# A change to a kernel

A Trainium2 kernel in raw Bass. Each change is traced through the code before it is run; then its result is given, and at the end why.

## The inputs

From the reference program:

~~~python
D_MODEL = 1024
BATCH = 1
SEQ = 512
DEPTH = 2
N_EVEN = (DEPTH + 1) // 2
N_ODD = DEPTH // 2
Q_BLOCK = 128
RMS_EPS = 1e-6
NEG_INF = -1e30
FOX_HEADS = 8
FOX_HEAD_DIM = 64
FOX_WIDTH = FOX_HEADS * FOX_HEAD_DIM
FORGET_BIAS_MEAN = 3.0
MLA_HEADS = 8
MLA_NOPE_DIM = 64
MLA_ROPE_DIM = 32
MLA_V_DIM = 64
MLA_Q_RANK = 384
MLA_KV_RANK = 256
ROPE_THETA = 10000.0
EVEN_IN_WIDTH = 3 * FOX_WIDTH + FOX_HEADS + MLA_Q_RANK + MLA_KV_RANK + MLA_ROPE_DIM
EVEN_MIX_WIDTH = FOX_WIDTH + MLA_HEADS * MLA_V_DIM
DIFF_HEADS = 8
DIFF_HEAD_DIM = 64
DIFF_V_DIM = 2 * DIFF_HEAD_DIM
ODD_IN_WIDTH = 4 * DIFF_HEADS * DIFF_HEAD_DIM + DIFF_HEADS * DIFF_V_DIM
ODD_MIX_WIDTH = DIFF_HEADS * DIFF_V_DIM
D_FF = 2816
CONV_WIDTH = 3
DEPTH_2 = 1
N_MIXERS = 2
DN_HEAD_DIM = 128
DN_HEADS = D_MODEL // DN_HEAD_DIM
DN_WIDTH = DN_HEADS * DN_HEAD_DIM
DN_CONV = 4
DN_CHUNK = 64
DN_IN = 4 * DN_WIDTH + 2 * DN_HEADS
SWA_HEAD_DIM = 64
SWA_HEADS = D_MODEL // SWA_HEAD_DIM
WINDOW = 128
def setup_inputs(seed=0):
    out = dict(first_inputs(seed))
    for name, value in second_inputs(seed + 1).items():
        if name != "x":
            out[name + "_2"] = value
    return out
def setup_inputs(seed=0):
    import zlib
    import numpy as np
    out = dict(_drawn_inputs(seed))
    spreads = {}
    factors = {'odd_lambda_k1': 2.72,
     'ffn_conv_b': 3.096,
     'norm_mix_2': 6.371,
     'norm_mlp_2': 18.443,
     'norm_final_2': 8.071,
     'dn_norm_w_2': 23.086}
    for name, (base, spread) in spreads.items():
        noise = np.random.default_rng([zlib.crc32(name.encode()), seed]).standard_normal(out[name].shape)
        drawn = base * np.exp(spread * noise) if base else spread * noise
        out[name] = jnp.asarray(drawn.astype(out[name].dtype))
    for name, factor in factors.items():
        out[name] = (out[name] * factor).astype(out[name].dtype)
    return out
~~~

## The kernel

This version passes the check below. Parts that the changes do not touch are left out, as marked.

~~~python
from contextlib import ExitStack
import numpy as np
import concourse.bass as bass
import concourse.mybir as mybir
F32 = mybir.dt.float32
F32R = mybir.dt.float32r
LOG_EXP = "natural_log_exp_and_others"
ACT = mybir.ActivationFunctionType
ALU = mybir.AluOpType
AX = mybir.AxisListType
P = 128
SEQ, DM = 512, 1024
# ... lines 13 to 99 left out
        before, self.open = dict(self.count), []
# ... lines 101 to 110 left out
def build(nc, dram, known):
    ctx = ExitStack()
    with ctx:
# ... lines 114 to 204 left out
        def pair_tile(e, i):
            o = P * (i * (i + 1) // 2)
            return prob[:, e, o:o + P * (i + 1)]
        def half(e):
            return slice(64 * e, 64 * e + 64)
        def head(u, e):
            return slice(64 * (2 * u + e), 64 * (2 * u + e) + 64)
        def pair_slot(m):
            g, n = m // 4, m % 4
            return (48, 76, 104, 147)[g] + (7, 7, 7, 6)[g] * n if g < 4 else 172 + 3 * (m - 16)
        def pairs_at(t, delay):
            return [m for m in range(32) if pair_slot(m) + delay == t]
        def pair_ends(t, delay):
            return [g for g in range(8) if pair_slot(4 * g + 3) + delay == t]
        def gate_slot(g):
            return (40, 40, 88, 106)[g]
        def even_split_slot(n):
            return 16 * n - 14 if n < 9 else (130, 146, 161, 174, 186)[n - 9]
        def value_unit(name, u):
            return u in (3, 7) if name == "even_in" else name == "odd_in" and u % 3 == 2
        def uq_bank(j):
            return (1, 7, 0)[j % 3]
        def out_bank(name, i, a_):
            return 7 if name == "even_out" and a_ == 2 and peeled(i) else a_
        def part(a):
            return slice(64 * a, 64 * a + 64)
        def token_half(f):
            return slice(256 * f, 256 * f + 256)
        def chunk(n):
            return slice(64 * n, 64 * n + 64)
        def blocks(ap):
            return ap.rearrange("p (n i) -> p n i", n=8)
        def over_free(cols):
            return cols.unsqueeze(2).to_broadcast([P, 8, 64])
        def over_chunks(m):
            return m.unsqueeze(1).to_broadcast([P, 8, 64])
        def chunk_cols(p, n, a, w):
            o = 256 * (n % 2) + 64 * a
            return qkv[:, 4 * p + n // 2, o:o + 64 * w]
        def key(p, e, n):
            return chunk_cols(p, n, 1 + e, 1)
        def query(p, e, n):
            return chunk_cols(p, n, 3 * e, 1)
        def keys(p, n):
            return chunk_cols(p, n, 1, 2)
        def key_query(p, e, n):
            return chunk_cols(p, n, 2 * e, 2)
        def output(p, n):
            return chunk_cols(p, n, 1, 2)
        def value(p, n):
            return qkv[:, 16 + 2 * p + n // 4, P * (n % 4):P * (n % 4) + P]
        def four_values(p, f):
            return qkv[:, 16 + 2 * p + f, :].rearrange("p (n d) -> p n d", n=4)
        def quarters(p):
            return qkv[:, 4 * p:4 * p + 4, :].rearrange("p t (n a i) -> p (t n) a i", n=2, a=4)
        def outputs(p, f):
            return qkv[:, 4 * p + 2 * f:4 * p + 2 * f + 2, :].rearrange("p t (n c) -> p (t n) c", n=2)[:, :, 64:192]
        def home(l):
            w, j = l // 6, l % 6
            kind, e = j // 2, j % 2
            if kind == 2:
                return qkv[:, 16 + 2 * w:18 + 2 * w, :].rearrange("p t (n e i) -> p (t n) e i", n=4, e=2)[:, :, 1 - e]
            return quarters(w)[:, :, (1 + e, 3 * e)[kind]]
        def z_pair(p):
            return (qkv[:, 16:18, :], qkv[:, 18:20, :], y[:, 0:2, :], y[:, 2:4, :])[p]
        def z_tile(l):
            return z_pair(l // 2)[:, l % 2, :]
        def z_half(p, f):
            return z_pair(p)[:, :, 256 * f:256 * f + 256]
        def state_event(p, n, e):
# ... lines 275 to 280 stand in the diff
        def prep_slot(p):
            return 48 * p + (12 if p == 0 else 0)
        def scan_slot(p, n, f):
            return 204 + 3 * (n - 4) + f if p == 3 and n >= 4 else 184 + 5 * n + (0, 2, 4)[f] if p == 3 else 48 * p + 40 + 2 * (3 * n + f)
        def scans_at(t, f):
            return [(p, n) for p in range(4) for n in range(8) if scan_slot(p, n, f) == t]
        def halves_at(t, slots):
# ... lines 288 to 294 stand in the diff
                 (slice(24, 28), 207, 211, (3, 0)), (slice(28, 32), 217, 218, (3, 1))]
        out_begin = ([(u, tl, k) for u in range(2) for tl in range(2) for k in range(6)]
                     + [(u, tl, k) for u in range(2) for tl in range(2) for k in (6, 7)])
        def diff_slot(h, i):
            n = TT - 1 - i
            return ((45, 56, 68, 84, 116, 132, 163, 178)[h] + (3, 3, 4, 4, 4, 4, 3, 3)[h] * n)
        def value_slot(h, i):
            n = TT - 1 - i
            return max(diff_slot(h, i) + 10, 48 * (h // 2 + 1) + 2 + n)
        def diff_tiles(t, delay):
            return [(h, i) for h in range(H) for i in reversed(range(TT)) if diff_slot(h, i) + delay == t]
        def value_tiles(t):
            return [(h, i) for h in range(H) for i in reversed(range(TT)) if value_slot(h, i) == t]
        def heads_at(t, delay):
            return [h for h in range(H) if value_slot(h, 0) + delay == t]
        def head_of(u):
            return 2 * (u // 3) + u % 3
        def qk_unit(h):
            return 3 * (h // 2) + h % 2
        after_out = ("ffn0_up0", "ffn1_up0")
        def looped(name, per):
            return NUNITS[name] // per
        def peels(name):
            return min(3, looped(name, 2))
        @block.sync
        def _(sp):
            def load(name, n, j, s):
                w = WIDTH[name]
                sp.dma_start(raw[s][:, 0:w].unsqueeze(1),
                             dram[name].rearrange("u p c -> p u c")[:, bass.ds(j, 1), :]).then_inc(w_in[s], 16)
            def first_weights(j):
                cols = slice(*PIECES[j])
                ins = sp.dma_start(raw[0][:, cols], dram["even_in"][0, :, cols])
                if j == 2:
                    ins.then_inc(w_in[0], 16)
                else:
                    ins.then_inc(*tick(f"first_loaded{j}", f"in.first{j}", 16))
            def features(k):
                sp.dma_start(x[:, k, :], dram["x"][:, k, :]).then_inc(*tick(f"loaded_x{k}", f"in.x{k}", 16))
            sp.dma_start(vec[:, 0:8], dram["vec"][:, 0:8]).then_inc(*tick("loaded_gain", "in.gain", 16))
            first_weights(0)
            features(0)
            features(1)
            first_weights(1)
            features(2)
            features(3)
            first_weights(2)
            for k in range(4, KT):
                features(k)
            sp.dma_start(raw[1][:, 0:SLOT // 2], dram["even_in"][1, :, 0:SLOT // 2]).then_inc(*tick("second_loaded", "in.second", 16))
            sp.dma_start(raw[1][:, SLOT // 2:], dram["even_in"][1, :, SLOT // 2:]).then_inc(w_in[1], 16)
            sp.dma_start(const[:], dram["const"]).then_inc(*tick("loaded_const", "in.const", 16))
            sp.dma_start(vec[:, 8:], dram["vec"][:, 8:]).then_inc(*tick("loaded_vec", "in.vec", 16))
            for name, units, _w in STREAMS:
                n0 = UNIT0[name]
                if name.startswith("even_") and name != "even_out":
                    for j in range(2 if n0 == 0 else 0, units):
                        n = n0 + j
                        if n >= 2:
                            sp.wait_ge(w_split, n - 1)
                        load(name, n, j, n % 2)
                elif name == "even_out":
                    for j in range(units):
                        if j in (1, 2):
                            g = j - 1
                            sp.wait_ge(*at(f"rope.rotated{g}"))
                            for r in range(4):
                                h = 4 * g + r
                                sp.dma_start(qM[64 * (1 - h % 2):64 * (1 - h % 2) + 32, h, :], sq[32 * r:32 * r + 32, g, :])\
                                    .then_inc(*tick(f"placed{h}", f"rope.placed{h}", 16))
# ... lines 365 to 1105 left out
        def _(act):
# ... lines 1107 to 1499 left out
                        diff_root(h // 2)
                for h in heads_at(t, 9):
                    if h % 2:
                        diff_hi(h - 1)
                for h in heads_at(t, 12):
                    if h % 2:
                        diff_hi(h)
            normed_out("odd_out", False, "ffn1_up0")
            ffn(1)
            act.dma_start(wba[:], dram["wba"]).then_inc(*tick("loaded_wba", "in.wba", 16))
            act.dma_start(dconst[:], dram["dconst"]).then_inc(*tick("loaded_dconst", "in.dconst", 16))
            post_pre("ffn1_down1", True, "ffn_post1", "mix2", "dn_qkv")
            act.wait_ge(*at("in.wba"))
            a(wbaH[:], wba[:], ACT.Copy).then_inc(*tick("dn_gate_act", "dn.wba_hi"))
            act.wait_ge(*at("in.dconst"))
            a(identD[:], ident, ACT.Copy)
            a(maskD[:], dconst[:, 256:320], ACT.Copy).then_inc(*tick("dn_gate_act", "dn.masks"))
            def tap3(l):
                evacuated("dn_qkv", l)
                if l >= 2:
                    act.wait_ge(*at(f"dn.silu{l - 2}"))
                a(y[:, l % 2, :], y[:, 2 + l % 2, :], ACT.Copy, scale=conv_col(3, l)).then_inc(*tick("dn_conv_act", f"dn.tap3.{l}"))
            def silu(l):
                act.wait_ge(*at(f"dn.tap0.{l}"))
                a(home(l), blocks(y[:, l % 2, :]), ACT.Silu).then_inc(*tick("dn_conv_act", f"dn.silu{l}"))
            def silu_z(l):
                evacuated("dn_z", l)
                a(z_tile(l), z_tile(l), ACT.Silu).then_inc(*tick("dn_z_act", f"dn.silu_z{l}"))
            def squares_of(what, p, kind, *clear):
                act.wait_ge(*at(f"dn.silu{6 * p + 2 * kind + 1}"))
                for event in clear:
                    act.wait_ge(*at(event))
                a(sq[:].rearrange("p a (n e i) -> p (a n) e i", n=4, e=2), quarters(p)[:, :, 1:3] if kind == 0 else quarters(p)[:, :, 0:4:3],
                  ACT.Square).then_inc(*tick("dn_sq_act", f"dn.{what}sq{p}"))
            def key_norm(p):
                act.wait_ge(*at(f"dn.ksum{p}"))
                a(lnss[:, p, :], lnss[:, p, :] if p else bank[7][:, 0:8], ACT.Ln, bias=eps)\
                    .then_inc(*tick("dn_scalar_act", f"dn.lnss{p}"))
            def key_exponents(p):
                act.wait_ge(*at(f"dn.exponents{p}"))
                for e in range(2):
                    last = a(key_size[part(1 - e), 8 * p:8 * p + 8], lnss[part(e), p, :], ACT.Exp, scale=0.5)
                last.then_inc(*tick("dn_scalar_act", f"dn.size{p}"))
                a(expo[:, p, 1, :], expo[:, p, 1, :], ACT.Exp).then_inc(*tick("dn_scalar_act", f"dn.expo{p}"))
            def softplus():
                act.wait_ge(*at("dn.z"))
                a(gates_abs, gates_raw, ACT.Abs).then_inc(*tick("dn_gate_act", "dn.abs"))
                nc.scalar.preload_act_table_set(LOG_EXP)
                a(coef, v("a_log", 0, 8), ACT.Exp)
                act.wait_ge(*at("dn.abs"))
                a(gates_abs, gates_abs, ACT.Exp, scale=-1.0).then_inc(*tick("dn_gate_act", "dn.expabs"))
                act.wait_ge(*at("dn.expabs"))
                a(gates_abs, gates_abs, ACT.Ln, bias=1.0).then_inc(*tick("dn_gate_act", "dn.ln"))
            def gates(t):
                if t == 5:
                    act.wait_ge(*at("dn.base"))
                    for e in range(2):
                        last = a(gl[:, e::2, :], bank[6][:, 256 + 32 * e:288 + 32 * e].rearrange("p (q n) -> p q n", q=4), ACT.Exp)
                    last.then_inc(*tick("dn_gate_act", "dn.totals"))
                    a(tok[:, 2, :], tok[:, 1, :], ACT.Exp).then_inc(*tick("dn_gate_act", "dn.egc"))
                    key_exponents(0)
            def gate_rows_out():
                act.wait_ge(*at("dn.rows"))
                act.dma_start(dram["gc_rows"], rowsG[:]).then_inc(*tick("dn_rows_stored", "dn.rows_stored", 16))
            def gate_rows_in(p):
                if p == 1:
                    act.wait_ge(*at("dn.rows_stored"))
                else:
                    act.wait_ge(*at(f"dn.din{p - 1}"))
                for e in range(2):
# ... lines 1570 to 1576 stand in the diff
                    squares_of("q", p, 1, f"dn.ksum{p}", *([f"dn.os{p - 2}.1"] if p >= 2 else []))
                for f in range(2):
                    if t == 11 + 4 * f:
                        act.wait_ge(*at(f"dn.k{p}.{f}"))
                        a(kTok[:, p % 2, 4 * f:4 * f + 4, :], bank[4][:].rearrange("p (n d) -> p n d", n=4), ACT.Copy)\
                            .then_inc(*tick("dn_prep_act", f"dn.kt{p}.{f}"))
            def scan(p, n):
                if n == 0:
                    act.wait_ge(*at(f"dn.expo{p}"))
                act.wait_ge(*at(f"scan.v{p}.{n}"))
                if n < 7:
                    for e in range(2):
                        last = a(vBlk[part(e), e, :], bank[5][part(e), 2 * P:3 * P], ACT.Copy, scale=expo[part(e), p, 1, n:n + 1])
                    last.then_inc(*tick("scan_act", f"scan.vd{p}.{n}"))
                a(vNew[:], bank[5][:, 2 * P:3 * P], ACT.Copy).then_inc(*tick("scan_act", f"scan.vn{p}.{n}"))
            def scan_read(p, n):
                act.wait_ge(*at(f"scan.ws{p}.{n}.1"))
                for e in range(2):
                    rows = part(e)
                    a(output(p, n)[rows, :], bank[5 + e][rows, P * e:P * e + P], ACT.Copy, scale=tok[rows, 2, 8 * p + n:8 * p + n + 1])\
                        .then_inc(*tick("scan_act", f"scan.read{p}.{n}.{e}"))
            def o_squared(p, f):
                act.wait_ge(*at(f"scan.o{p}.{4 * f + 3}"))
                act.wait_ge(*at(f"dn.os2.{f}" if p == 3 else f"dn.qsum{p + 1}"))
                a(sq[:, f, :].rearrange("p (n d) -> p n d", n=4), outputs(p, f), ACT.Square).then_inc(*tick("dn_sq_act", f"dn.osq{p}.{f}"))
            def head_hi(p, f):
                act.wait_ge(*at(f"dn.gated{p}.{f}"))
                a(o_half(oH, p, f), z_half(p, f), ACT.Copy).then_inc(*tick("dn_back_act", f"dn.hi{p}.{f}"))
            hi_early("dn_qkv", 3)
            for l in (0, 1):
                tap3(l)
            for l in (0, 1):
                silu(l)
            squares_of("k", 0, 0)
            for l in (2, 3):
                tap3(l)
            silu(2)
            softplus()
            key_norm(0)
            tap3(4)
            silu(3)
            for t in range(208 + len(out_begin)):
                for p, n in scans_at(t, 0):
                    if n:
                        scan_read(p, n)
                for p, n in scans_at(t, 1):
                    scan(p, n)
                gates(t)
                if t == 10:
                    gate_rows_out()
                for p in range(1, 4):
                    if t == prep_slot(p - 1) + 8:
                        gate_rows_in(p)
# ... lines 1630 to 1636 stand in the diff
                for l in range(8):
# ... lines 1638 to 1647 stand in the diff
                for cols, _, slot, (p, f) in roots:
                    if t == slot:
                        act.wait_ge(*at(f"dn.var{p}.{f}"))
                        if (p, f) != (3, 1):
                            nc.scalar.preload_act_table_set(LOG_EXP)
                        a(o_inv[:, cols], o_inv[:, cols], ACT.Ln, scale=1.0 / P).then_inc(*tick("dn_scalar_act", f"dn.log{p}.{f}"))
                        act.wait_ge(*at(f"dn.log{p}.{f}"))
                        a(o_inv[:, cols], o_inv[:, cols], ACT.Exp, scale=-0.5).then_inc(*tick("dn_scalar_act", f"dn.inverse{p}.{f}"))
                for p, f in halves_at(t - 2, back_at):
                    head_hi(p, f)
                if (t % 16 in (3, 5) and t < 192) or t in (196, 197, 209, 213):
                    u, f = t // 16 + 4, (t % 16 // 5 if t < 208 else t // 213)
                    hi_early(*(("dn_qkv", u) if u < 12 else ("dn_z", u - 12) if u < 16 else ("dn_out", u - 16)), f=f)
                if t == 219:
                    act.wait_ge(*at("dn_out.first_half"))
                    hi_half(UNIT0["dn_out"] + 2, 0)
            for i in ev.loop(act, 2, peel=2):
                for a_ in range(4):
                    if i * 4 + a_ == 0:
                        act.wait_ge(mm_done, TILE0["dn_out"] + 2)
                        hi_half(UNIT0["dn_out"] + 2, 1)
                    if i * 4 + a_ == 1:
                        hi_early("dn_out", 3)
                    if i * 4 + a_ == 6:
                        hi_early("dn_out", 4)
                    tile_out("dn_out", i, a_, "x1")
            hi_early("mlp_up0")
            norm_summed("mlp2")
            hi_early("mlp_up0", 2)
            for g in range(2):
                name = f"mlp_up{g}"
                for i in ev.loop(act, looped(name, 2), peel=int(g == 0)):
                    for s in range(2):
                        hi_next(name, i, s, early=2 * (g == 0))
                        for tl in range(2):
                            c = 2 * s + tl
                            act.wait_ge(*at(f"{name}.mid{c}", i))
                            a(mH[:, bass.ds(i * 4 + c, 1), :], y[:, 4 + c, :].unsqueeze(1), ACT.Copy)\
                                .then_inc(*tick("mlp_act", f"{name}.hi{c}"))
                stream_down(f"mlp_down{g}", ("x0", "x1")[g])
            def final_out(l, f):
                cols = token_half(f)
                act.wait_ge(*at(f"mlp_down2.out{l}.{f}"))
                if (l, f) == (6, 0):
                    act.wait_ge(*at("mlp_down2.ss4"))
                if (l, f) == (7, 0):
                    act.wait_ge(*at("mlp_down2.ss5"))
                a(sq[:, l % 2, cols], x[:, l, cols], ACT.Square).then_inc(*tick("out_act", f"mlp_down2.sq{l}.{f}"))
                a(y[:, l, cols], x[:, l, cols], ACT.Copy, scale=v("final", l)).then_inc(*tick("out_gain_act", f"final.gain{l}.{f}"))
            def out_scaled(t):
                act.wait_ge(*at(f"final.inverse{t // 2}"))
                act.wait_ge(*at(f"out.turned{t}"))
                a(xout[:, t, 0:512], bank[(5, 0)[t % 2]][:], ACT.Copy, scale=stat[:, t:t + 1])\
                    .then_inc(*tick("out_scaled_act", f"out.copied{t}.0"))
            a(small[:, 61:62], eps, ACT.Sqrt)
            for l in range(4, 6):
                hi_early("mlp_down2", l - 3)
                evacuated("mlp_down2", l - 4)
                act.wait_ge(*at(f"mlp_down1.tile{l - 2}.ss"))
                a(sq[:, l % 2, :], x[:, l, :], ACT.Square).then_inc(*tick("out_act", f"mlp_down2.sq{l}"))
                a(y[:, l, :], x[:, l, :], ACT.Copy, scale=v("final", l)).then_inc(*tick("out_gain_act", f"final.gain{l}"))
            hi_early("mlp_down2", 3)
            final_out(6, 0)
            final_out(7, 0)
            half_root("final", 0)
            final_out(6, 1)
            for t in range(2):
                out_scaled(t)
            final_out(7, 1)
# ... lines 1717 to 1723 left out
        def _(dve):
# ... lines 1725 to 2163 left out
            def diff_lo(h):
                dve.wait_ge(*at(f"diff.hi{h}"))
                stt(dL[:, h, :], bank[5][:], lamt[:, 70:71], dH[:, h, :].bitcast(F32), ALU.mult, ALU.subtract)\
                    .then_inc(*tick("diff_dve", f"diff.lo{h}"))
            dve.wait_ge(*at("in.dist"))
            for l in range(4):
                odd_evict(l)
            lo_early("odd_in", 3)
            dve.wait_ge(*at("lam.minus"))
            for t in range(40, 12 * 16 + 32):
                if t % 8 == 0 and t <= 12 * 16:
                    odd_evict(t // 8 - 1)
                for h, i in diff_tiles(t, 4):
                    diff_prob(h, i)
                for h in heads_at(t, 2):
                    diff_mean(h)
                for h in heads_at(t, 6):
                    if h % 2:
                        diff_factors(h // 2)
                        diff_scaled(h - 1)
                        diff_scaled(h)
                for h in heads_at(t, 10):
                    if h % 2:
                        diff_lo(h - 1)
                for h in heads_at(t, 13):
                    if h % 2:
                        diff_lo(h)
                for h, i in diff_tiles(t, 0):
                    diff_biased(h, i)
                if t % 16 in (5, 7) and t < 12 * 16 + 16 and t > 48:
                    lo_half(UNIT0["odd_in"] + t // 16 + 1, t % 16 // 7)
                if t == 12 * 16 + 17:
                    lo_half(UNIT0["odd_out"] + 2, 0)
            normed_out("odd_out", False, "ffn1_up0")
            ffn(1)
            dve.wait_ge(*at("dn.wba_hi"))
            tt(wbaL[:], wba[:], wbaH[:].bitcast(F32), ALU.subtract).then_inc(*tick("dn_gate_dve", "dn.wba"))
            def evicted(l):
                done("dn_qkv", l)
                b = (0, 1, 2, 3, 4, 5)[l] if l < 6 else l % 2
                if l >= 2:
                    dve.wait_ge(*at(f"dn.tap0.{l - 2}"))
                tt(y[:, 2 + l % 2, :], bank[b][:], rinv, ALU.mult).then_inc(evac, 1)
            def taps(ls):
                for tap in (2, 1, 0):
                    for l in ls:
                        d = 3 - tap
                        dve.wait_ge(*at(f"dn.tap{tap + 1}.{l}"))
                        stt(y[:, l % 2, d:], y[:, 2 + l % 2, 0:SEQ - d], conv_col(tap, l), y[:, l % 2, d:],
                            ALU.mult, ALU.add).then_inc(*tick("dn_conv_dve", f"dn.tap{tap}.{l}"))
            def evicted_z(l):
                done("dn_z", l)
                if l in (4, 5):
                    dve.wait_ge(*at(f"dn.silu{18 + l}"))
                tt(z_tile(l), bank[l % 2][:], rinv, ALU.mult).then_inc(evac, 1)
            def tap(l, n):
                d = 3 - n
                dve.wait_ge(*at(f"dn.tap{n + 1}.{l}"))
                stt(y[:, l % 2, d:], y[:, 2 + l % 2, 0:SEQ - d], conv_col(n, l), y[:, l % 2, d:],
                    ALU.mult, ALU.add).then_inc(*tick("dn_conv_dve", f"dn.tap{n}.{l}"))
            def gate_inputs():
                dve.wait_ge(*at("dn.ba"))
                by8 = bank[6][:, 0:64].rearrange("p (n k) -> p k n", k=8)
                tt(gates_raw, by8, v("dt_bias", 0, 8).unsqueeze(2).to_broadcast([P, 8, 8]), ALU.add)\
                    .then_inc(*tick("dn_gate_dve", "dn.z"))
            def gate_logs():
                dve.wait_ge(*at("dn.z"))
                dve.wait_ge(*at("dn.ln"))
                chain(stt(gates_raw, gates_raw, 0.0, gates_abs, ALU.max, ALU.add), "dn_gate_dve", "dn.softplus")
# ... lines 2233 to 2239 stand in the diff
                    quad = [tok[:, m, :].rearrange("p (q n) -> p q n", q=4) for m in (16, 1)]
                    chain(tt(base_k[:, :, 0, :], quad[1], quad[0], ALU.subtract), "dn_gate_dve", "dn.begun")
# ... lines 2242 to 2253 stand in the diff
                dve.wait_ge(*at(f"dn.kk{p}"))
                dve.wait_ge(*at(f"dn.qsum{p - 1}"))
                if p >= 2:
                    dve.wait_ge(*at(f"dn.os{p - 2}.0"))
                chain(tt(blocks(sq[:, 0, :]), blocks(bank[4][:]), over_chunks(eye), ALU.mult), "dn_scalar_dve", f"dn.diag{p}")
                nc.vector.tensor_reduce(lnss[:, p, :], blocks(sq[:, 0, :]), AX.X, ALU.add).then_inc(*tick("dn_scalar_dve", f"dn.ksum{p}"))
            def key_base(p):
                dve.wait_ge(*at(f"dn.lnss{p}"))
                dve.wait_ge(*at("dn.base"))
                tt(shift[:, p, :], lnss[:, p, :], base_k[:, p, 0, :], ALU.add).then_inc(*tick("dn_scalar_dve", f"dn.shift{p}"))
# ... lines 2264 to 2270 stand in the diff
                        .then_inc(*tick("dn_prep_dve", f"dn.din{p}"))
                if t == (1 if p else 2):
                    dve.wait_ge(*at(f"dn.kk{p}"))
                    dve.wait_ge(*at(f"dn.dec{p}"))
                    chain(tt(lt[:], bank[4 if p else 3][:], dec[:], ALU.mult), "dn_prep_dve", f"dn.lt{p}")
                    chain(tt(blocks(yp), blocks(lt[:]), over_chunks(firsts), ALU.mult), "dn_prep_dve", f"dn.first{p}")
                    chain(tt(blocks(yp), over_chunks(eye), blocks(yp), ALU.subtract), "dn_prep_dve", f"dn.y{p}.0")
                    nc.vector.transpose(xT[:], yp).then_inc(*tick("dn_prep_dve", f"dn.x{p}.0"))
                if t == 4:
                    dve.wait_ge(*at(f"dn.qk{p}"))
                    for e in range(2):
                        last = tt(attnBlk[part(e), p % 2, :, part(e)], blocks(bank[2][part(e), :]), blocks(dec[part(e), :]), ALU.mult)
                    last.then_inc(*tick("dn_prep_dve", f"dn.attn{p}"))
                if t == 8:
                    dve.wait_ge(*at(f"dn.qsum{p}"))
                    ts(q_floor[:, 8 * p:8 * p + 8], bank[4][:, 0:8], EPS, EPS * P * P, ALU.add, ALU.mult)\
                        .then_inc(*tick("dn_prep_dve", f"dn.qs{p}"))
                for rnd in range(1, 6):
                    if t == 4 + 4 * rnd:
                        dve.wait_ge(*at(f"dn.lx{p}.{rnd}"))
                        tt(blocks(dec[:]), blocks(bank[2][:]), over_chunks(merges[rnd - 1]), ALU.mult)\
                            .then_inc(*tick("dn_prep_dve", f"dn.t{p}.{rnd}"))
                    if t == 6 + 4 * rnd:
                        dve.wait_ge(*at(f"dn.xx{p}.{rnd}"))
                        dve.wait_ge(*at(f"dn.y{p}.{rnd - 1}"))
                        if rnd < 5:
                            chain(tt(yp, yp, bank[3][:], ALU.subtract), "dn_prep_dve", f"dn.y{p}.{rnd}")
                            nc.vector.transpose(xT[:], yp).then_inc(*tick("dn_prep_dve", f"dn.x{p}.{rnd}"))
                        else:
                            for e in range(2):
                                last = tt(yBlk[part(1 - e), p % 2, :, part(e)], blocks(yp[part(e), :]), blocks(bank[3][part(e), :]), ALU.subtract)
                            last.then_inc(*tick("dn_prep_dve", f"dn.y{p}.{rnd}"))
                for f in range(2):
                    if t == 19 + 4 * f:
                        dve.wait_ge(*at(f"dn.v{p}.{f}"))
                        dve.wait_ge(*at(f"dn.size{p}"))
                        b4 = key_size[:, 8 * p + 4 * f:8 * p + 4 * f + 4].unsqueeze(2).to_broadcast([P, 4, P])
                        tt(four_values(p, f), bank[4][:].rearrange("p (n d) -> p n d", n=4), b4,
                           ALU.mult).then_inc(*tick("dn_prep_dve", f"dn.bv{p}.{f}"))
            def scan_right(p, n):
                if n == 1:
                    dve.wait_ge(*at("dn.minus"))
                for e in range(2):
                    dve.wait_ge(*at(f"scan.ws{p}.{n}.{e}"))
                    rows = part(1 - e)
                    last = stt(R[rows, :], bank[5 + e][rows, P * e:P * e + P], minus_egc[rows, p, n:n + 1], value(p, n)[rows, :], ALU.mult, ALU.add)
                last.then_inc(*tick("scan_dve", f"scan.r{p}.{n}"))
            def scan_state(p, n):
                if n < 7:
                    dve.wait_ge(*at(f"scan.kv{p}.{n}"))
                if n == 0:
                    for e in range(2):
                        nc.vector.tensor_copy(S[:, 2 * p + e, :], bank[7][:, P * e:P * e + P])\
                            .then_inc(*tick("scan_dve", f"scan.state{p}.{n}.{e}"))
                    dve.wait_ge(*at(f"scan.at{p}.{n}"))
                    nc.vector.tensor_copy(output(p, n), bank[6][:, 0:P]).then_inc(*tick("scan_dve", f"scan.o{p}.{n}"))
                    return
                if n == 1:
                    dve.wait_ge(*at("dn.totals"))
                for e in range(2 if n < 7 else 0):
                    h = 2 * p + e
                    dve.wait_ge(*at(state_event(p, n, e)))
                    stt(S[:, h, :], S[:, h, :], gl[:, h, n:n + 1], bank[7][:, P * e:P * e + P], ALU.mult, ALU.add)\
                        .then_inc(*tick("scan_dve", f"scan.state{p}.{n}.{e}"))
                dve.wait_ge(*at(f"scan.read{p}.{n}.1"))
                dve.wait_ge(*at(f"scan.at{p}.{n}"))
                tt(output(p, n), output(p, n), bank[6][:, 0:P], ALU.add).then_inc(*tick("scan_dve", f"scan.o{p}.{n}"))
            def o_summed(p, f):
                dve.wait_ge(*at(f"dn.osq{p}.{f}"))
                o = 8 * p + 4 * f
                nc.vector.tensor_reduce(o_sums[:, o:o + 4], sq[:, f, :].rearrange("p (n d) -> p n d", n=4), AX.X, ALU.add)\
                    .then_inc(*tick("dn_scalar_dve", f"dn.os{p}.{f}"))
            def o_scaled(p, f):
                o = 8 * p + 4 * f
                dve.wait_ge(*at(f"dn.inverse{max(p, 1)}.{f if p == 3 else 1}"))
                tt(outputs(p, f), outputs(p, f), o_inv[:, o:o + 4].unsqueeze(2).to_broadcast([P, 4, P]), ALU.mult)\
                    .then_inc(*tick("dn_back_dve", f"dn.scaled{p}.{f}"))
            def o_gated(p, f):
                dve.wait_ge(*at(f"dn.back{p}.{f}"))
                dve.wait_ge(*at(f"dn.silu_z{2 * p + 1}"))
                turned = bank[4][:].rearrange("p (n e i) -> p e n i", n=4, e=2)
                for e in range(2):
                    z = z_half(p, f)[:, e, :].rearrange("p (n i) -> p n i", n=4)
                    last = stt(z, turned[:, e], v("dn_norm"), z, ALU.mult, ALU.mult)
                last.then_inc(*tick("dn_back_dve", f"dn.gated{p}.{f}"))
            def head_lo(p, f):
                dve.wait_ge(*at(f"dn.hi{p}.{f}"))
                tt(o_half(oL, p, f), z_half(p, f), o_half(oH, p, f).bitcast(F32), ALU.subtract)\
                    .then_inc(*tick("dn_back_dve", f"dn.lo{p}.{f}"))
            for l in (0, 1):
                evicted(l)
            for n in (2, 1, 0):
                for l in (0, 1):
                    tap(l, n)
            for l in (2, 3):
                evicted(l)
            dve.wait_ge(*at("dn.ba_rows"))
            tt(rows16[:], bank[7][0:16, :], rinv[0:16, :], ALU.mult).then_inc(*tick("dn_gate_dve", "dn.ba_scaled"))
            for n in (2, 1, 0):
                tap(2, n)
            lo_early("dn_qkv", 3)
            gate_inputs()
            for n in (2, 1, 0):
                tap(3, n)
            evicted(4)
            gate_logs()
            for t in range(208 + len(out_begin)):
                for p, n in scans_at(t, 0):
                    if n:
                        scan_right(p, n)
                for p, n in scans_at(t, 2):
                    scan_state(p, n)
                gates(t)
                for p in range(4):
                    prep(p, t - prep_slot(p))
# ... lines 2386 to 2400 stand in the diff
                for cols, slot, _, (p, f) in roots:
                    if t == slot:
                        for q in range(cols.start // 8, (cols.stop + 7) // 8):
                            dve.wait_ge(*at(f"dn.qs{q}"))
                        dve.wait_ge(*at(f"dn.os{p}.{f}"))
                        tt(o_inv[:, cols], o_sums[:, cols], q_floor[:, cols], ALU.add).then_inc(*tick("dn_scalar_dve", f"dn.var{p}.{f}"))
                for p, f in halves_at(t, scaled_at):
                    o_scaled(p, f)
                for p, f in halves_at(t - 1, back_at):
                    o_gated(p, f)
                for p, f in halves_at(t - 3, back_at):
                    head_lo(p, f)
                if (t % 16 in (7, 9) and t < 208) or t in (213, 214):
                    u, f = t // 16 + 4, (t % 16 // 9 if t < 208 else t // 214)
                    n = UNIT0["dn_qkv"] + u
                    lo_half(n, f)
                if t == 224:
                    lo_half(UNIT0["dn_out"] + 2, 0)
            clear_sums("dn_out")
            for i in ev.loop(dve, 2, peel=2):
                for a_ in range(4):
                    if i * 4 + a_ == 0:
                        lo_half(UNIT0["dn_out"] + 2, 1)
                    if i * 4 + a_ == 1:
                        lo_early("dn_out", 3)
                    if i * 4 + a_ == 6:
                        lo_early("dn_out", 4)
                    tile_out("dn_out", i, a_, "x1")
            lo_early("mlp_up0")
            inverse_kept("mlp2", "mlp_up0")
            for g in range(2):
                name = f"mlp_up{g}"
                for i in ev.loop(dve, looped(name, 2), peel=int(g == 0)):
                    for s in range(2):
                        lo_next(name, i, s, early=2 * (g == 0))
                        for tl in range(2):
                            c = 2 * s + tl
                            done(name, i * 4 + c)
                            tt(y[:, c, :], bank[c][:], rinv, ALU.mult).then_inc(evac, 1)
                            dve.wait_ge(evac, i * 4 + (c + 1 + TILE0[name]))
                            stt(y[:, 4 + c, :], y[:, c, :], 0.0, y[:, c, :], ALU.max, ALU.mult)\
                                .then_inc(*tick("mlp_dve", f"{name}.mid{c}"))
                            dve.wait_ge(*at(f"{name}.hi{c}", i))
                            t1 = bass.ds(i * 4 + c, 1)
                            tt(mL[:, t1, :], y[:, 4 + c, :].unsqueeze(1), mH[:, t1, :].bitcast(F32), ALU.subtract)\
                                .then_inc(*tick("mlp_dve", f"{name}.lo{c}"))
                stream_down(f"mlp_down{g}", ("x0", "x1")[g])
            def final_half(l, f):
                cols = token_half(f)
                if f:
                    done("mlp_down2", l - 4)
                else:
                    dve.wait_ge(*at(f"mlp_down2.half{l}"))
                tt(x[:, l, cols], x[:, l, cols], bank[2 if l == 6 else 3 + f][:, cols], ALU.add)\
                    .then_inc(*tick("tail_dve", f"mlp_down2.out{l}.{f}"))
            def final_inverse(f):
                dve.wait_ge(*at(f"final.root{f}"))
                nc.vector.reciprocal(stat[:, 2 * f:2 * f + 2], small[:, 2 * f:2 * f + 2])\
                    .then_inc(*tick("norm_dve", f"final.inverse{f}"))
            def out_scaled(t):
                dve.wait_ge(*at(f"final.inverse{t // 2}"))
                dve.wait_ge(*at(f"out.turned{t}"))
                ts(xout[:, t, 512:1024], bank[(6, 1)[t % 2]][:], stat[:, t:t + 1], None, ALU.mult)\
                    .then_inc(*tick("out_scaled_dve", f"out.copied{t}.1"))
            for l in range(4, 6):
                lo_early("mlp_down2", l - 3)
                done("mlp_down2", l - 4)
                tt(x[:, l, :], x[:, l, :], bank[l - 4][:], ALU.add).then_inc(evac, 1)
                dve.wait_ge(*at(f"mlp_down2.sq{l}"))
                dve.wait_ge(*at("mlp_down1.tile3.ss" if l == 4 else "mlp_down2.ss4"))
# ... lines 2471 to 2576 left out
        cut = FF_GROUPS[0]
# ... lines 2578 to 2620 left out
~~~

## The check

Each version is built for the chip and then run in the instruction-level simulator with its race detector on. The run must end, and the outputs must be finite and agree with the reference within bounds. A version can fail by a data race, a semaphore race, a deadlock, NaN or inf, wrong values, a read of memory that it has not written, or a refusal by the build. The simulator fills memory that was never written with NaN and refuses most reads of bytes that still belong to an earlier tile.

## Change 1, to the kernel above

~~~diff
--- before.py
+++ after.py
@@ -275,6 +275,8 @@
             return f"scan.state{p}.{n - 1}.{e}"
         def conv_slot(l):
             return 8 * (l - 5)
+        def first_tap(l):
+            return 2 if l in (10, 16, 22) else 1
         def conv_col(tap, l):
             w, j = l // 6, l % 6
             return v("dn_conv", 24 * tap + (8, 0, 16)[j // 2] + 2 * w + j % 2)
@@ -288,7 +290,7 @@
             return [(i // 2, i % 2) for i in range(8) if slots[i] == t]
         def o_half(buf, p, f):
             return buf[:, 2 * p:2 * p + 2, 256 * f:256 * f + 256]
-        squared_at = [scan_slot(p, 4 * f + 3, 2) + (2 if (p, f) != (3, 1) else 1) for p in range(4) for f in range(2)]
+        squared_at = [scan_slot(p, 4 * f + 3, 2) + ((5 if f and p < 3 else 2) if (p, f) != (3, 1) else 1) for p in range(4) for f in range(2)]
         scaled_at = [168, 172, 178, 182, 194, 197, 213, 219]
         back_at = [170, 174, 182, 186, 198, 202, 214, 220]
         roots = [(slice(0, 16), 143, 154, (1, 1)), (slice(16, 24), 187, 190, (2, 1)),
@@ -1570,7 +1572,7 @@
                     act.dma_start(blocks(gcB[part(e), :]), dram["gc_rows"][8 * p:8 * p + 8, part(e)].unsqueeze(0).to_broadcast([64, 8, 64]))\
                         .then_inc(*tick(f"dn_rows_loaded{p}", f"dn.rows_in{p}" if e else None, 16))
             def prep(p, t):
-                if t == (-5 if p else 1):
+                if t == (-3 if p else 1):
                     act.wait_ge(*at(f"dn.din{p}"))
                     a(dec[:], dec[:], ACT.Exp).then_inc(*tick("dn_prep_act", f"dn.dec{p}"))
                 if t == 1:
@@ -1630,7 +1632,7 @@
                 for p in range(4):
                     prep(p, t - prep_slot(p))
                 for l in range(4, 24):
-                    if t == conv_slot(l) + 1 and l > 4:
+                    if t == conv_slot(l) + first_tap(l) and l > 4:
                         tap3(l)
                     if t == conv_slot(l) + (8 if l > 4 else 14):
                         silu(l)
@@ -1638,10 +1640,10 @@
                     if t == (196 if l == 5 else 208 if l == 7 else 154 + 8 * l):
                         silu_z(l)
                 for p in range(1, 4):
-                    if t == 48 * p - 8:
+                    if t == 48 * p - 6:
                         nc.scalar.preload_act_table_set(LOG_EXP)
                         key_norm(p)
-                    if t == 48 * p - 6:
+                    if t == 48 * p - 4:
                         key_exponents(p)
                 for p, f in halves_at(t, squared_at):
                     o_squared(p, f)
@@ -2233,7 +2235,7 @@
                 stt(gates_log, gates_raw, -1.0, coef.unsqueeze(2).to_broadcast([P, 8, 8]), ALU.mult, ALU.mult)\
                     .then_inc(*tick("dn_gate_dve", "dn.gates"))
             def gates(t):
-                if t == 4:
+                if t == 2:
                     dve.wait_ge(*at("dn.gates"))
                     dve.wait_ge(*at("dn.gc"))
                     chain(nc.vector.tensor_copy(tok[:, 1, :], bank[6][:, 64:96]), "dn_gate_dve", "dn.gc_copied")
@@ -2242,12 +2244,12 @@
                     tt(base_k[:, :, 1, :], bank[6][:, 96:128].rearrange("p (q n) -> p q n", q=4), base_k[:, :, 0, :], ALU.subtract)\
                         .then_inc(*tick("dn_gate_dve", "dn.base"))
                     key_base(0)
-                if t == 6:
+                if t == 9:
                     dve.wait_ge(*at("dn.egc"))
                     for e in range(2):
                         last = ts(tok[part(1 - e), 11, :], tok[part(e), 2, :], -1.0, None, ALU.mult)
                     last.then_inc(*tick("dn_gate_dve", "dn.minus"))
-                if t == 8:
+                if t == 7:
                     dve.wait_ge(*at("dn.rows_turned"))
                     nc.vector.tensor_copy(rowsG[:], bank[7][0:32, 0:P]).then_inc(*tick("dn_gate_dve", "dn.rows"))
             def key_sums(p):
@@ -2264,7 +2266,7 @@
                 tt(expo[:, p, 1, :], base_k[:, p, 1, :], lnss[:, p, :], ALU.subtract).then_inc(*tick("dn_scalar_dve", f"dn.exponents{p}"))
             def prep(p, t):
                 yp = yT
-                if t == (-6 if p else 0):
+                if t == (-4 if p else 0):
                     dve.wait_ge(*at(f"dn.masked{p}" if p else "dn.spread0"))
                     dve.wait_ge(*at(f"dn.shift{p}"))
                     tt(blocks(dec[:]), blocks(gcB[:] if p else bank[2][:]), over_free(shift[:, p, :]), ALU.subtract)\
@@ -2386,15 +2388,15 @@
                 for l in range(4, 24):
                     if t == conv_slot(l) and l > 4:
                         evicted(l)
-                    if t - conv_slot(l) in ((2, 4, 6) if l > 4 else (10, 11, 12)):
-                        tap(l, {2: 2, 4: 1, 6: 0, 10: 2, 11: 1, 12: 0}[t - conv_slot(l)])
+                    if t - conv_slot(l) in ((first_tap(l) + 1, 4, 6) if l > 4 else (10, 11, 12)):
+                        tap(l, {2: 2, 3: 2, 4: 1, 6: 0, 10: 2, 11: 1, 12: 0}[t - conv_slot(l)])
                 for l in range(8):
                     if t == 152 + 8 * l:
                         evicted_z(l)
                 for p in range(1, 4):
                     if t == 48 * p - 9:
                         key_sums(p)
-                    if t == 48 * p - 7:
+                    if t == 48 * p - 5:
                         key_base(p)
                 for p, f in halves_at(t - 1, squared_at):
                     o_summed(p, f)
~~~

### Trace

1. The hunks in diff order.
 - Hunk 1 adds `first_tap(l)`, which is 2 for l in (10, 16, 22) and 1 otherwise.
 - Hunk 2 moves `squared_at` for f = 1, p < 3 from +2 to +5. It touches `sq[:, 1]`, `o_sums`, and the `osq` and `os` events.
 - Hunk 3 moves ACT's Exp of `dec` for p > 0 from t = -5 to -3.
 - Hunk 4 makes ACT's `tap3(l)` use `first_tap`. It touches `y` and `dn_conv_act`.
 - Hunk 5 moves `key_norm` from 48p-8 to 48p-6 and `key_exponents` from 48p-6 to 48p-4. It touches `lnss`, `key_size` and `expo`.
 - Hunks 6 and 7 move DVE `gates`: base from 4 to 2, minus from 6 to 9, rows from 8 to 7. They touch `tok`, `base_k`, `rowsG`, and banks 6 and 7.
 - Hunk 8 moves DVE `din` for p > 0 from -6 to -4, which touches `dec`.
 - Hunk 9 makes DVE's first tap use `first_tap(l) + 1`, and moves `key_base` from 48p-7 to 48p-5.

2. Taps (hunks 1, 4, 9). For l = 10, `conv_slot` is 40.
 - DVE evicts at 40, ACT runs `tap3(10)` at 42, and DVE runs `tap(10, 2)` at 43, where the dictionary gives 3 -> 2. Taps 1 and 0 follow at 44 and 46, and silu at 48.
 - For l = 11 the tuple is (2, 4, 6), so difference 3 never matches and no tap runs twice.
 - For l = 4 the tuple (10, 11, 12) is unchanged.
 - `y[:, 0, :]` is overwritten by `tap3(10)` after `act.wait_ge(*at(f"dn.silu{l - 2}"))`, and silu 8 is issued at 32.
 - The last special one, l = 22, has slot 136: tap3 at 138 and taps at 139, 140, 142.
 - Each tap still waits for `dn.tap{n+1}`, so the chain is ordered by events.

3. Key path (hunks 3, 5, 8, 9), for p = 1.
 - `key_sums` is at DVE 39, `key_norm` at ACT 42, `key_base` at DVE 43, `key_exponents` at ACT 44, `din` at DVE 44 and the Exp of `dec` at ACT 45.
 - Each consumer waits by name on `ksum`, `lnss`, `exponents`, `shift` or `din`, and each producer stands in an earlier slot, or in an earlier position of the other engine's queue.
 - At t = 44 DVE's `din` needs `dn.shift1`, which was issued at 43.
 - For p = 3 the slots are 135, 138, 139, 140, 140 and 141, in the same order.

4. Does the later write of `dec` meet an old reader?
 - On VectorE pair 0 last uses `dec` through `dn.t0.5` at slot 12 + 24 = 36. `dn.y0.5` follows at 38 and waits for `dn.xx0.5`.
 - The new write at 44 is later than the old one at 42, so it gains distance.
 - The first reader of the new `dec`, at prep t = 1 (slot 49), waits for `dn.dec1`, which is issued at 45. Closed.

5. ACT function sets. After the preload at 42 come Ln at 42, Exp at 44 and Exp at 45; the next Silu is at 48. No Silu falls between them. The Trainium skill (ScalarE: Activation LUTs) says a function missing from the active set gives a wrong result without a fault, but that the back end normally puts a load before each activation that needs one. The order here stays sound either way.

6. Gates (hunks 6 and 7).
 - At t = 2 DVE waits for `dn.gates`, which it issued itself in `gate_logs` before the loop, and for `dn.gc` from PE, whose lines are left out.
 - `key_base(0)` waits for `dn.lnss0`, issued by ACT before its loop.
 - ACT at t = 5 waits for `dn.base`, now earlier.
 - DVE work displaced behind the gate at t = 2 is `tap(5, 2)`, `tap(4, 2)` and `tap(4, 1)`. Their shown consumers are the remaining taps and silu 4 at ACT 6 and silu 5 at ACT 8, none of which feeds the gate path shown.
 - Rows at 7 precede ACT's store at 10.
 - Minus at 9 follows `dn.egc` from ACT 5, and precedes its first shown reader, `scan_right(0, 1)` at slot 40 + 6 = 46.
 - What PE does between these events is left out. Nothing printed closes a cycle.

7. Does delaying the f = 1 squares disturb `sq`?
 - `scan_slot(p, 7, 2)` for p < 3 is 48p + 40 + 2*(21 + 2) = 48p + 86.
 - The square moves from 48p + 88 to 48p + 91, and its sum on DVE from 48p + 89 to 48p + 92. That gives ACT 91, 139, 187 and DVE 92, 140, 188.
 - `squares_of("q", 2, ...)` at 97 waits for `dn.os0.1`, issued at 92. For p = 3 it is at 145 and waits for `dn.os1.1`, issued at 140.
 - `key_sums` uses `sq[:, 0]` only, and waits for `os{p - 2}.0`, whose slot did not move.
 - `o_squared(3, 1)` at ACT 216 waits for `dn.os2.1` at DVE 188. The buffer has no overlap.

8. Do the consumers of the sums still come after them? The readers of `dn.os` in program order include DVE's `roots` loop:
 `for cols, slot, _, (p, f) in roots:` `if t == slot:` ... `dve.wait_ge(*at(f"dn.os{p}.{f}"))`.
 - Entry `(slice(0, 16), 143, 154, (1, 1))`: the wait for `dn.os1.1` is at 143 and the increment at 140. In order.
 - Entry `(slice(16, 24), 187, 190, (2, 1))`: the wait for `dn.os2.1` is at DVE t = 187. `squared_at[5]` was 182 + 2 = 184, with its sum at 185. It is now 182 + 5 = 187.
 - `for p, f in halves_at(t - 1, squared_at): o_summed(p, f)` therefore issues `o_summed(2, 1)` at t = 188, one trip after the wait.

9. Could something else satisfy that wait?
 - `dn.os2.1` is ticked on `dn_scalar_dve`, and every printed tick on that semaphore is on a DVE instruction.
 - `o_summed(2, 1)` is the only instruction ticking that event, and it sits behind the wait on the same queue. The Trainium skill (PSUM, engine versus sequencer instructions) states that VectorE's queue is strict FIFO, so it cannot overtake.
 - The roots table is unchanged context in hunk 2, so 187 still stands. DVE stops at t = 187 for good.
 - ACT then reaches its own roots entry at 190 and waits for `dn.var2.1`, which never comes.

10. The remaining entries: (3, 0) waits at 207 and its sum is at 206; (3, 1) waits at 217 and its sum is at 217, earlier in the same trip because `o_summed` stands before `roots`. Both hold. Only the (2, 1) entry is inverted.

11. Weighing. The taps, key path, `dec` and `sq` accesses are closed by named waits, and the gate moves show no printed fault. The self-wait on `dn.os2.1` holds on every schedule. The forecast is a hang with VectorE waiting at slot 187 for its own later increment.

Verdict before the run: it deadlocks (chance of passing: 3 in 100).

### Result

The version deadlocked.

~~~text
DeadlockException: Deadlock detected!
simulate(): machine quiescent with 22 timeline(s) still parked — deadlock:
  core 0 I-12679: parked on SemWait { wait: SyncWait { sync_type: semaphore, id: 171, ant_name: Some("dn_back_dve"), wait_mode: sem_ge_imm, wait_value: Some(11), wait_reg: None }, receive_overhead_ns: 8 }
  core 0 I-16312: parked on SemWait { wait: SyncWait { sync_type: semaphore, id: 198, ant_name: Some("dn_scalar_dve"), wait_mode: sem_ge_imm, wait_value: Some(22), wait_reg: None }, receive_overhead_ns: 7 }
[cut]
~~~

## Trying a fix

Steps 8 and 9 found it. `dn_scalar_dve` >= 22 fits `dn.os2.1`: 20 ticks precede trip 187, `dn.var2.1` is 21, the sum 22. `dn_back_dve` >= 11 fits `dn.gated1.1`, behind that wait. The message is cut. Moving the root entry to 188 keeps the later square.

~~~diff
--- before.py
+++ after.py
@@ -294,5 +294,5 @@
         scaled_at = [168, 172, 178, 182, 194, 197, 213, 219]
         back_at = [170, 174, 182, 186, 198, 202, 214, 220]
-        roots = [(slice(0, 16), 143, 154, (1, 1)), (slice(16, 24), 187, 190, (2, 1)),
+        roots = [(slice(0, 16), 143, 154, (1, 1)), (slice(16, 24), 188, 190, (2, 1)),
                  (slice(24, 28), 207, 211, (3, 0)), (slice(28, 32), 217, 218, (3, 1))]
         out_begin = ([(u, tl, k) for u in range(2) for tl in range(2) for k in range(6)]
~~~

At trip 188 `o_summed(2, 1)` stands before the `roots` loop, so `dn.os2.1` becomes tick 21 and `dn.var2.1` tick 22. ACT takes the variance at 190 and the first scaling that needs its inverse is at 194. `o_gated(1, 1)` at 187 no longer waits behind the root. Both ticks stay on VectorE, in order. A race in left-out PE lines could still show, but the failing run already got past the early gate moves. Chance of passing: 92 in 100.

The patched version passed the check.

The run confirms that moving VectorE's (2, 1) root entry to 188 ends the deadlock; the patched version was not run on a chip. The patch cures the fault and keeps every hunk. It gives up one trip between the variance and ScalarE's root at 190. Offset 4 for (2, 1) in `squared_at` is another place: the sum would then stand in trip 187, before `roots`. No hunk was tested alone.

## Why change 1 failed

The deciding rule comes from the code: an engine cannot pass a wait whose only increment stands later in its own stream. Before the change the offset 2 protected these lines: the square of (2, 1) stood at 184 and its sum at 185, two trips ahead of the wait at 187.

A chip would hang too: nothing else increments `dn.os2.1`, and the skill's page on debugging hangs lists an unsatisfiable semaphore wait as a cause (not run).

The trace in hindsight. The forecast was right, for the real cause. Step 8 decided it, by setting 187 for the wait against 188 for the sum, and step 9 showed that no other instruction can meet it.

One statement in step 9 is false: "ACT then reaches its own roots entry at 190". ScalarE never gets there. It stops at 188 in `head_hi(1, 1)`, which waits for `dn.gated1.1`, and VectorE issues that after its `roots` loop in trip 187.

Step 6 left TensorE's side open. The patched version keeps the gate, key, tap and square moves and differs from the failing one only in VectorE's slot of one `roots` entry, so its pass settles those doubts for the simulator.

To carry over. When a slot table in a statically scheduled kernel is shifted, recompute every entry against the hand-written slots that wait on its results, and compare positions within the waiting engine's own stream, here the sum at 188 against the `roots` wait at 187.
